# A change to a kernel

A Trainium2 kernel in Tile. Each change is traced through the code before it is run; then its result is given, and at the end why.

## The inputs

From the reference program:

~~~python
D_MODEL = 1024
BATCH = 1
SEQ = 128
DEPTH = 2
DEC_BATCH = 1
DEC_SEQ = 512
PAST_LEN = 256
GRID_W = 64
N_MIXERS = 3
N_ATTN = len(range(0, DEPTH, N_MIXERS))
N_REC = len(range(1, DEPTH, N_MIXERS))
N_FOUR = len(range(2, DEPTH, N_MIXERS))
ATTN_HEADS = 8
ATTN_DH = D_MODEL // ATTN_HEADS // 2
ATTN_DV = 2 * ATTN_DH
ROPE_THETA = 10000.0
Q_BLOCK = 128
REC_HEADS = 8
REC_DK = D_MODEL // REC_HEADS
REC_DV = D_MODEL // REC_HEADS
REC_CHUNK = 16
FOUR_GROUPS = 4
FOUR_DG = D_MODEL // FOUR_GROUPS
D_FF = ((8 * D_MODEL // 3 + 255) // 256) * 256
N_MOD = 6
EPS = 1e-6
kernel_name = 'hybrid_diffattn_hgrn2_fnet_prefix_dit_step'
F32 = jnp.float32
_drawn_inputs = setup_inputs
def setup_inputs(seed: int = 0) -> dict:
    key = jax.random.key(seed)
    ks = jax.random.split(key, 24)
    nrm = jax.random.normal
    d = D_MODEL
    return {
        'x_prompt': nrm(ks[0], (BATCH, SEQ, d), F32),
        'x_sample': nrm(ks[1], (DEC_BATCH, DEC_SEQ, d), F32),
        'cache_attn_k': nrm(ks[2], (DEC_BATCH, N_ATTN, PAST_LEN, ATTN_HEADS, 2, ATTN_DH), F32),
        'cache_attn_v': nrm(ks[3], (DEC_BATCH, N_ATTN, PAST_LEN, ATTN_HEADS, ATTN_DV), F32),
        'state_hgrn': 0.5 * nrm(ks[4], (DEC_BATCH, N_REC, 2, REC_HEADS, REC_DK, REC_DV), F32),
        'c': nrm(ks[5], (DEC_BATCH, d), F32),
        'c_ctx': nrm(ks[6], (d,), F32),
        'w_ada': nrm(ks[7], (DEPTH, d, N_MOD * d), F32) * d ** -0.5,
        'b_ada': 0.02 * nrm(ks[8], (DEPTH, N_MOD * d), F32),
        'g_norm_mix': 1.0 + 0.02 * nrm(ks[9], (DEPTH, d), F32),
        'g_norm_ffn': 1.0 + 0.02 * nrm(ks[10], (DEPTH, d), F32),
        'w_qkv_attn': nrm(ks[11], (N_ATTN, d, 3 * d), F32) * d ** -0.5,
        'lam_attn': 0.1 * nrm(ks[12], (N_ATTN, 4, ATTN_DH), F32),
        'g_subln_attn': 1.0 + 0.02 * nrm(ks[13], (N_ATTN, ATTN_DV), F32),
        'w_o_attn': nrm(ks[14], (N_ATTN, d, d), F32) * d ** -0.5,
        'w_in_rec': nrm(ks[15], (N_REC, d, 5 * d), F32) * d ** -0.5,
        'lb_logits_rec': 0.5 * nrm(ks[16], (2, DEPTH, REC_HEADS * REC_DK), F32),
        'g_out_rec': 1.0 + 0.02 * nrm(ks[17], (N_REC, REC_DV), F32),
        'w_o_rec': nrm(ks[18], (N_REC, d, d), F32) * d ** -0.5,
        'w_four': nrm(ks[19], (N_FOUR, d, d), F32) * d ** -0.5,
        'w_ffn_in': nrm(ks[20], (DEPTH, d, 2 * D_FF), F32) * d ** -0.5,
        'w_ffn_out': nrm(ks[21], (DEPTH, D_FF, d), F32) * D_FF ** -0.5,
        'g_final': 1.0 + 0.02 * nrm(ks[22], (d,), F32),
    }
def setup_inputs(seed=0):
    import zlib
    import numpy as np
    out = dict(_drawn_inputs(seed))
    spreads = {}
    factors = {'state_hgrn': 8.0,
     'g_norm_mix': 3.073,
     'g_norm_ffn': 3.06,
     'g_subln_attn': 4.652,
     'g_out_rec': 22.662,
     'g_final': 7.71,
     'cache_attn_k': 8.0,
     'cache_attn_v': 8.0}
    for name, (base, spread) in spreads.items():
        noise = np.random.default_rng([zlib.crc32(name.encode()), seed]).standard_normal(out[name].shape)
        drawn = base * np.exp(spread * noise) if base else spread * noise
        out[name] = jnp.asarray(drawn.astype(out[name].dtype))
    for name, factor in factors.items():
        out[name] = (out[name] * factor).astype(out[name].dtype)
    return out
~~~

## The kernel

This version passes the check below. Parts that the changes do not touch are left out, as marked.

~~~python
import math
from contextlib import ExitStack
from itertools import chain
import numpy as np
import concourse.bass as bass
import concourse.tile as tile
from concourse import mybir
from concourse.masks import make_identity
from concourse._compat import with_exitstack
F32 = mybir.dt.float32
F32R = mybir.dt.float32r
U8 = mybir.dt.uint8
AF = mybir.ActivationFunctionType
ALU = mybir.AluOpType
AX = mybir.AxisListType
PSUM = bass.MemoryType.PSUM
DRAM = bass.MemoryType.DRAM
P = 128
D = 1024
KT = D // P
NT = 5
TOK = NT * P
HTOK = TOK // 2
H = 8
DH = 64
NKV = 6
# ... lines 27 to 30 left out
LAM_INIT = 0.8 - 0.6 * math.exp(0.0)
FF_GROUPS = [(0, 8), (8, 15), (15, 22)]
@with_exitstack
def trunk_kernel(ctx: ExitStack, tc: tile.TileContext, I, O):
    nc = tc.nc
    cp = ctx.enter_context(tc.tile_pool(name="const", bufs=1))
    wp = ctx.enter_context(tc.tile_pool(name="weights", bufs=1))
    gp = ctx.enter_context(tc.tile_pool(name="acts", bufs=1))
    ps_now = {}
    def open_psum(sc, name, mm, tp):
        ps_now["pool"] = sc.enter_context(tc.tile_pool(name=name, bufs=1, space=PSUM, reuse_waits="tile"))
        ps_now["mm"], ps_now["tp"] = mm, tp
        return ps_now["pool"]
# ... lines 44 to 54 left out
    def matmul(*a, **k):
        in_order(nc.tensor.matmul(*a, **k))
    def transpose(*a, **k):
        in_order(nc.tensor.transpose(*a, **k))
    def mm_tile(shape, name):
        return ps_now["pool"].tile(shape, F32, name=name, tag="mm", bufs=ps_now["mm"])
    def tp_tile(shape, name):
        return ps_now["pool"].tile(shape, F32, name=name, tag="tp", bufs=ps_now["tp"])
    def xo_tile(name):
        return gp.tile([P, D], F32, name=name, tag="xo", bufs=5)
    ident = cp.tile([P, P], F32, name="ident")
    make_identity(nc, ident)
    mhalf = cp.tile([P, 8], F32, name="mhalf")
# ... lines 68 to 133 stand in the diff
            v = v.rearrange("p (a b) -> p a b", a=dims[0])
        elif len(dims) == 3:
            v = v.rearrange("p (a b c) -> p a b c", a=dims[0], b=dims[1])
        if len(dims) < 3:
            nc.sync.dma_start(out=v, in_=src)
        elif dims[0] <= dims[1]:
            for a in range(dims[0]):
                nc.sync.dma_start(out=v[:, a], in_=src[:, a])
        else:
            for b in range(dims[1]):
                nc.sync.dma_start(out=v[:, :, b], in_=src[:, :, b])
        return r[:, :n]
    def load_split(src, dims, lo_eng):
        r = load_raw(src, dims)
        n = r.shape[1]
        hi = wp.tile([P, 1024], F32R, name="wh", tag="wh", bufs=6)
        lo = wp.tile([P, 1024], F32R, name="wl", tag="wl", bufs=6)
# ... lines 151 to 164 stand in the diff
                matmul(
                    ps[32 * j : 32 * j + 32, :],
                    lhs,
                    r[:, 256 * j : 256 * j + 256],
                    start=(k == 0),
                    stop=(k == KT),
                )
            if k < KT:
# ... lines 173 to 178 stand in the diff
                    out=gdram[l, 0 if m == 2 else 1, :, 256 * j : 256 * j + 256], in_=R[32 * j : 32 * j + 2, :]
                )
        else:
            tp = tp_tile([P, 2 * P], "adatp")
            for i in range(2):
                transpose(tp[:, i * P : (i + 1) * P], R[:, i * P : (i + 1) * P], ident)
            w = {0: 0, 1: 1, 3: 2, 4: 3}[m]
            tv = tp.rearrange("p (i j c) -> p j i c", i=2, j=4)
            for g in range(2):
                dst = adaC[:, l, w, g, :].rearrange("p (j i) -> p j i", i=2)
# ... lines 189 to 195 stand in the diff
                        1.0,
                        vcol[:, o : o + KT].rearrange("p (j i) -> p j i", i=2),
# ... lines 198 to 217 stand in the diff
        return ss
    def sum_of(sq):
        if len(sq) > 1:
            nc.gpsimd.tensor_tensor(sq[1], sq[0], sq[1], ALU.add)
        return sq[-1]
    def region_tiles(pl):
        return (
# ... lines 225 to 293 stand in the diff
                QL = ap_.tile([P, 2, TOK], F32R, name="QL", tag="QL", bufs=2)
                V = ap_.tile([P, NKV + 1, 2, P], F32R, name="V", tag="V", bufs=2)
                heads[h] = (K, KP, QH, QL, V)
                def put_k(dst, src):
                    nc.scalar.activation(dst, src, AF.Copy)
                    nc.vector.tensor_tensor(dst[64:128], src[64:128], dst[64:128], ALU.subtract)
# ... lines 300 to 309 stand in the diff
                    n = 0
                    for k in range(KT):
                        wh, wl = (w[:, 384 * (k % 2) : 384 * (k % 2) + 384] for w in ch[k // 2])
                        for a, b in ((hT[0], wh), (hT[0], wl), (hT[1], wh)):
                            matmul(ps, a[:, k, ts_], b, start=(n == 0), stop=(n == 3 * KT - 1))
# ... lines 315 to 319 left out
                                ckd = ap_.tile([P, 2, 2, DH], F32, name="ckd", tag="ckd", bufs=2)
                                for dup in range(2):
                                    nc.sync.dma_start(out=ckd[:, :, dup, :], in_=ck[:, t, h])
                                cvr = ap_.tile([P, P], F32, name="cvr", tag="cvr", bufs=2)
# ... lines 324 to 336 left out
                        nkv_ = ap_.tile([P, 2 * P], F32, name="nkv", tag="nkv", bufs=1)
# ... lines 338 to 380 left out
            def scores(h, t):
                K, KP, QH, QL, V = heads[h]
# ... lines 383 to 387 left out
                rc = ap_.tile([P, 2], F32, name="rc", tag="rc", bufs=3)
                es = []
                for c in range(2):
                    S = psB.tile([P, 1024], F32, name="S", tag="S", bufs=2)
# ... lines 392 to 408 left out
            def turn(h, t, nkv, pd, rc, V):
                PH = ap_.tile([P, NKV, P], F32R, name="PH", tag="PH", bufs=1)
                PL = ap_.tile([P, NKV, P], F32R, name="PL", tag="PL", bufs=1)
                for c0 in range(0, nkv, 3):
                    m = min(3, nkv - c0)
                    tp = tp_tile([P, 3, P], "ptp")
                    for i in range(m):
                        transpose(tp[:, i, :], pd[:, (c0 + i) * P : (c0 + i + 1) * P], ident)
# ... lines 417 to 423 stand in the diff
                    vt = V[:, NKV if t == 0 else j].rearrange("p a d -> p (a d)")
                    for pp in (PH, PL):
                        matmul(ps, pp[:, j, :], vt, start=(n == 0), stop=(n == 2 * nkv - 1))
                        n += 1
                ol = ap_.tile([P, P], F32, name="ol", tag="ol", bufs=1)
                nc.scalar.activation(ol, ps[:, P:], AF.Copy)
                o = ap_.tile([P, P], F32, name="o", tag="o", bufs=2)
                nc.vector.tensor_tensor(o, ps[:, :P], ol, ALU.add)
# ... lines 432 to 480 stand in the diff
            psB = open_psum(sc, "psrec", 3, 1)
            wr = I["w_in_rec"][0].rearrange("(k p) (x h d) -> p k x h d", p=P, x=5, h=H)
            st = I["state_hgrn"][0, 0]
            heads = {}
            def view(X, off, *dims):
                return bass.AP(tensor=X.tensor, offset=X.offset + off, ap=[list(X.ap[0])] + [list(d) for d in dims])
            def project(h):
                CD = rp.tile([P, 2, TOK], F32, name="CD", tag="CD", bufs=2)
                Q2 = rp.tile([P, 2, TOK], F32, name="Q2", tag="Q2", bufs=2)
                F2 = rp.tile([P, 2, TOK], F32, name="F2", tag="F2", bufs=2)
                q = rp.tile([P, TOK], F32, name="q", tag="q", bufs=1)
                kd = rp.tile([P, TOK], F32, name="kd", tag="kd", bufs=1)
# ... lines 493 to 500 stand in the diff
                        hs = slice(half * HTOK, (half + 1) * HTOK)
                        n = 0
                        for k in range(KT):
                            if which == 2:
                                wh, wl = (w[:, P * k : P * k + P] for w in chb)
                            else:
                                c0 = 256 * (k % 4) + P * which
                                wh, wl = (w[:, c0 : c0 + P] for w in ch[k // 4])
# ... lines 509 to 517 left out
                        else:
# ... lines 519 to 522 left out
                            nc.vector.tensor_scalar(
                                view(CD, d * TOK + half * HTOK, [2, HTOK // 2], [1 + (1 - 2 * d) * TOK, 2]),
                                F2[:, d, hs].rearrange("p (a b) -> p a b", b=2),
                                -1.0,
                                1.0,
                                ALU.mult,
                                ALU.add,
                            )
# ... lines 531 to 537 stand in the diff
                    n = 0
                    for k in range(KT):
                        wh, wl = (w[:, 256 * (k % 4) : 256 * (k % 4) + 256] for w in cg[k // 4])
                        for a, b in ((hT[0], wh), (hT[0], wl), (hT[1], wh)):
                            matmul(ps, a[:, k, ts_], b, start=(n == 0), stop=(n == 3 * KT - 1))
                            n += 1
                        if k in (1, 3, 5):
                            yield
                    nc.scalar.activation(v[:, t], ps[:, :P], AF.Copy)
# ... lines 547 to 552 stand in the diff
                pa = psB.tile([P, 1024], F32, name="pa", tag="pa", bufs=2)
                for t in range(NT):
                    ts_ = slice(t * P, (t + 1) * P)
                    matmul(pa[:, ts_], kd[:, ts_], q[:, ts_], start=True, stop=True)
                nc.scalar.activation(A.rearrange("p t s -> p (t s)"), pa[:, :TOK], AF.Copy)
                S = {}
# ... lines 559 to 648 left out
                pos = psB.tile([P, 1024], F32, name="po", tag="pa", bufs=2)
                for t in range(NT):
# ... lines 651 to 653 left out
                    if t:
                        matmul(o, Q2[:, 1, ts_], S[0, t], start=False, stop=False)
                        matmul(o, Q2[:, 0, ts_], S[1, t], start=False, stop=True)
                    po[t] = o
                    jk = rp.tile([P, P], F32, name="jk", tag="jk", bufs=1)
                    nc.scalar.activation(jk, o, AF.Square, accum_out=ss[:, t : t + 1])
# ... lines 660 to 686 stand in the diff
            def ha_tile():
# ... lines 688 to 736 stand in the diff
                hs = slice(half * HTOK, (half + 1) * HTOK)
                pss = []
                for u in range(2):
                    ps = mm_tile([P, HTOK], "psgu")
# ... lines 741 to 759 left out
            for gi, (f0, f1) in enumerate(FF_GROUPS):
                gT = region_tiles(reg_o)
                if gi == 0:
                    first = [ffn_chunks(f) for f in (0, 1)]
                    for half in range(2):
                        for f in range(2):
                            ffn_in(f, first[f], gT, f, half)
                for f in range(max(f0, 2), f1):
# ... lines 768 to 774 stand in the diff
                    if last and half == 1:
                        if l == 0:
                            nxt = region_tiles(reg_h)
                            def after(t):
                                nc.sync.dma_start(out=xdram[t], in_=xs[t])
                                norm_after(t, 1, 0, nxt)
                        else:
# ... lines 782 to 785 left out
                            def after(t):
                                yt = xr_tile()
                                sq = [
                                    row_sumsq(xs[t][:, 512 * i : 512 * i + 512], yt[:, 512 * i : 512 * i + 512])
                                    for i in range(2)
                                ]
                                rs = rstd_of(sum_of(sq), 1, 1.0 / D)
                                nc.vector.scalar_tensor_tensor(yt, xs[t], rs, gf, ALU.mult, ALU.mult)
# ... lines 794 to 821 stand in the diff
    inv = (10000.0 ** (-np.arange(16, dtype=np.float64) / 16)).astype(np.float32)
    ang = (pos[:, :, None] * inv).astype(np.float32).astype(np.float64)
    cos, sin = np.cos(ang), np.sin(ang)
    c = np.stack([cos, cos], 2).reshape(512, 64)
    s = np.stack([-sin, sin], 2).reshape(512, 64)
    sc = np.array([0.125, 1.0])
    cos_tab = (c[:, None, :] * sc[None, :, None]).astype(np.float32)
    sin_tab = np.repeat(s[:, None, :] * sc[None, :, None], 2, axis=1).astype(np.float32)
    cos_tab = cos_tab.reshape(4, P, 2, 64).transpose(1, 0, 2, 3)
    sin_tab = sin_tab.reshape(4, P, 4, 64).transpose(1, 0, 2, 3)
# ... lines 832 to 835 left out
        same = (i[:, None] // (2 * w)) == (i[None, :] // (2 * w))
# ... lines 837 to 854 left out
def kernel(**inputs):
# ... lines 856 to 858 left out
    arrays, I, O = {}, {}, {}
# ... lines 860 to 863 left out
        I[name] = nc.dram_tensor(name, a.shape, mybir.dt.from_np(a.dtype), kind="ExternalInput").ap()
    for name, shape in _OUTS.items():
        O[name] = nc.dram_tensor(name, shape, F32, kind="ExternalOutput").ap()
# ... lines 867 to 876 left out
~~~

## The check

Each version is built for the chip and then run in the instruction-level simulator with its race detector on. The run must end, and the outputs must be finite and agree with the reference within bounds. A version can fail by a data race, a semaphore race, a deadlock, NaN or inf, wrong values, a read of memory that it has not written, or a refusal by the build. The simulator fills memory that was never written with NaN and refuses most reads of bytes that still belong to an earlier tile. Tile gives a tile its slot at its first write; tiles of one tag take their slots in the order in which the code first writes them, while other ready work may be reordered; a deadlock over slots is found when the kernel is built. The race detector takes semaphore waits and drains, with what follows from them, as order. Queue order serves between TensorE's matmuls and transposes, except in the row-tile case below; on another engine it does not order a compute instruction's write after an earlier compute instruction's read, whatever the distance. It also counts as data races, when nothing orders them, two engines on one PSUM bank and 32-partition quadrant, reads included; two matmuls from different row tiles of one tiling mode into one bank and quadrant; and two Pool instructions in which different Q7 cores both read or both write the same 16 partitions, the cores being counted from each operand's start partition. A wait on an engine's compute instruction covers its earlier compute instructions. Most reads of SBUF or PSUM bytes last written under another tensor's name are refused, padding included.

## Change 1, to the kernel above

~~~diff
--- before.py
+++ after.py
@@ -68,66 +68,37 @@
     nc.gpsimd.memset(mhalf, -0.5)
     ones_r = cp.tile([1, 32], F32, name="ones_r")
     nc.vector.memset(ones_r, 1.0)
-    vrows = xo_tile("vrows")[:, :P]
-    nc.vector.memset(vrows, 0.0)
-    nc.sync.dma_start(out=vrows[0:8], in_=I["c_ctx"].rearrange("(k p) -> k p", p=P))
-    nc.sync.dma_start(out=vrows[8:16], in_=I["c"][0].rearrange("(k p) -> k p", p=P))
-    nc.sync.dma_start(out=vrows[16:32], in_=I["g_norm_mix"].rearrange("l (k p) -> (l k) p", p=P))
-    nc.sync.dma_start(out=vrows[32:48], in_=I["g_norm_ffn"].rearrange("l (k p) -> (l k) p", p=P))
-    nc.sync.dma_start(out=vrows[48:80], in_=I["lb_logits_rec"].rearrange("a l (k p) -> (a l k) p", p=P))
-    nc.sync.dma_start(out=vrows[80:81], in_=I["g_subln_attn"])
-    nc.sync.dma_start(out=vrows[81:82], in_=I["g_out_rec"])
-    lamx = xo_tile("lamx")
-    lamt = lamx[:, : 4 * DH].rearrange("p (a d) -> p a d", a=4)
-    nc.sync.dma_start(
-        out=lamt.rearrange("p a d -> p (a d)"),
-        in_=I["lam_attn"].rearrange("o a d -> o (a d)").to_broadcast([P, 4 * DH]),
-    )
+    sc0 = ExitStack()
+    psB0 = open_psum(sc0, "psattn", 2, 2)
+    crows = xo_tile("crows")[:, :P]
+    nc.vector.memset(crows, 0.0)
+    nc.sync.dma_start(out=crows[0:8], in_=I["c_ctx"].rearrange("(k p) -> k p", p=P))
+    nc.sync.dma_start(out=crows[8:16], in_=I["c"][0].rearrange("(k p) -> k p", p=P))
+    psc = tp_tile([P, P], "psc")
+    transpose(psc, crows, ident)
+    cT = cp.tile([P, KT, 32], F32, name="cT")
+    nc.vector.memset(cT, 0.0)
+    nc.scalar.activation(cT[:, :, 0:2], psc[:, 0:16].rearrange("p (g k) -> p k g", g=2), AF.Silu)
+    def spare_slots():
+        while True:
+            for tag, n in (("wr", 3), ("wh", 6), ("wl", 6)):
+                for _ in range(n):
+                    yield tag, n
     cosT = cp.tile([P, 4, 2, DH], F32, name="cosT")
     sinT = cp.tile([P, 4, 4, DH], F32, name="sinT")
     masks = cp.tile([P, 7, P], U8, name="masks")
-    sc0 = ExitStack()
-    psB0 = open_psum(sc0, "psattn", 2, 2)
-    psv = tp_tile([P, P], "psv")
-    transpose(psv, vrows, ident)
-    vcol = cp.tile([P, 82], F32, name="vcol")
-    nc.vector.tensor_copy(vcol, psv[:, :82])
-    cT = cp.tile([P, KT, 32], F32, name="cT")
-    nc.vector.memset(cT, 0.0)
-    nc.scalar.activation(cT[:, :, 0:2], vcol[:, 0:16].rearrange("p (g k) -> p k g", g=2), AF.Silu)
-    gsub = cp.tile([P, 1], F32, name="gsub")
-    nc.vector.tensor_scalar(gsub, vcol[:, 80:81], 1.0 - LAM_INIT, None, ALU.mult)
-    gout = vcol[:, 81:82]
-    lamp = lamx[:, 512 : 512 + 2 * DH].rearrange("p (a d) -> p a d", a=2)
-    lv = lamt.rearrange("p (a b) d -> p a b d", b=2)
-    nc.vector.tensor_tensor(lamp, lv[:, :, 0, :], lv[:, :, 1, :], ALU.mult)
-    lams = cp.tile([P, 2], F32, name="lams")
-    nc.vector.tensor_reduce(lams, lamp, AX.X, ALU.add)
-    nc.scalar.activation(lams, lams, AF.Exp)
-    nlam = cp.tile([P, 1], F32, name="nlam")
-    nc.vector.tensor_tensor(nlam, lams[:, 1:2], lams[:, 0:1], ALU.subtract)
-    nc.vector.tensor_scalar(nlam, nlam, LAM_INIT, None, ALU.subtract)
-    lbv = vcol[:, 48:80].rearrange("p (a l k) -> p a l k", a=2, l=2)
-    lbm = cp.tile([P, 2, KT], F32, name="lbm")
-    nc.vector.tensor_tensor(lbm, lbv[:, :, 0, :], lbv[:, :, 1, :], ALU.max)
-    lbe = cp.tile([P, 2, 2, KT], F32, name="lbe")
-    for l in range(2):
-        nc.vector.tensor_tensor(lbe[:, l], lbv[:, :, l, :], lbm, ALU.subtract)
-    nc.scalar.activation(lbe, lbe, AF.Exp)
-    nc.vector.tensor_tensor(lbm, lbe[:, 0], lbe[:, 1], ALU.add)
-    nc.vector.reciprocal(lbm, lbm)
-    for l in range(2):
-        nc.vector.tensor_tensor(lbe[:, l], lbe[:, l], lbm, ALU.mult)
-    lb = cp.tile([P, 2, KT], F32, name="lb")
-    nc.vector.tensor_tensor(lb, lbe[:, 0], lbe[:, 1], ALU.add)
-    nc.vector.tensor_tensor(lb, lb, lbe[:, 0], ALU.subtract)
-    omlb = cp.tile([P, 2, KT], F32, name="omlb")
-    nc.vector.tensor_scalar(omlb, lb, -1.0, 1.0, ALU.mult, ALU.add)
     adaC = cp.tile([P, 2, 4, 2, KT], F32, name="adaC")
     gdram = dp.tile([2, 2, 2, D], F32, name="gdram")
     xdram = dp.tile([NT, P, D], F32, name="xdram")
-    def load_raw(src, dims):
-        r = wp.tile([P, 1024], F32, name="wr", tag="wr", bufs=3)
+    def drain(gen):
+        for _ in gen:
+            pass
+    def take(gen, n=1):
+        for _ in range(n):
+            next(gen, None)
+    def load_raw(src, dims, slots=None):
+        tag, n = next(slots) if slots else ("wr", 3)
+        r = wp.tile([P, 1024], F32, name="wr", tag=tag, bufs=n)
         n = int(np.prod(dims))
         v = r[:, :n]
         if len(dims) == 2:
@@ -151,14 +122,16 @@
         nc.scalar.activation(hi[:, :n], r, AF.Copy)
         lo_eng.tensor_tensor(lo[:, :n], r, hi[:, :n], ALU.subtract)
         return hi[:, :n], lo[:, :n]
-    def ada(l, m):
-        ps = mm_tile([P, 256], "psada")
+    def ada(l, m, ps=None, slots=None):
+        if ps is None:
+            ps = mm_tile([P, 256], "psada")
         for k in range(KT + 1):
             if k < KT:
-                r = load_raw(I["w_ada"][l, k * P : (k + 1) * P, m * D : (m + 1) * D], [D])
+                r = load_raw(I["w_ada"][l, k * P : (k + 1) * P, m * D : (m + 1) * D], [D], slots)
                 lhs = cT[:, k, :]
             else:
-                r = wp.tile([1, D], F32, name="brow", tag="wr", bufs=3)
+                tag, n = next(slots) if slots else ("wr", 3)
+                r = wp.tile([1, D], F32, name="brow", tag=tag, bufs=n)
                 nc.sync.dma_start(out=r, in_=I["b_ada"][l : l + 1, m * D : (m + 1) * D])
                 lhs = ones_r
             for j in range(4):
@@ -173,6 +146,9 @@
                 yield
         R = cp.tile([P, 256], F32, name="adaR", tag="adaR", bufs=1)
         nc.scalar.activation(R, ps, AF.Copy)
+        ada_put(l, m, R)
+        yield
+    def ada_put(l, m, R):
         if m in (2, 5):
             for j in range(4):
                 nc.sync.dma_start(
@@ -189,7 +165,7 @@
                 if m in (0, 3):
                     nc.vector.tensor_copy(dst, tv[:, :, :, g])
                 else:
-                    o = (16 if m == 1 else 32) + KT * l
+                    o = (0 if m == 1 else 16) + KT * l
                     nc.vector.scalar_tensor_tensor(
                         dst,
                         tv[:, :, :, g],
@@ -198,20 +174,106 @@
                         ALU.add,
                         ALU.mult,
                     )
-        yield
-    def load_gates(pl, l, gi):
+    def load_gates(gate_tile, l, gi):
         out = []
         for g in range(2):
-            t = pl.tile([P, D], F32, name="gate", tag="gate", bufs=2)
+            t = gate_tile()
             nc.sync.dma_start(out=t, in_=gdram[l, gi, g : g + 1, :].to_broadcast([P, D]))
             out.append(t)
         return out
+    def ada_parts(l, m):
+        R = cp.tile([P, 256], F32, name="adaR", tag="adaR", bufs=1)
+        steps = [(cT[:, k, :], I["w_ada"][l, k * P : (k + 1) * P, m * D : (m + 1) * D], P) for k in range(KT)]
+        steps.append((ones_r, I["b_ada"][l : l + 1, m * D : (m + 1) * D], 1))
+        for i in range(0, len(steps), 3):
+            raw = []
+            for lhs, src, n in steps[i : i + 3]:
+                r = wp.tile([n, D], F32, name="ar", tag="wr", bufs=3)
+                nc.sync.dma_start(out=r, in_=src)
+                raw.append((lhs, r))
+            yield
+            ps = mm_tile([P, 256], "psada")
+            for k, (lhs, r) in enumerate(raw):
+                for j in range(4):
+                    matmul(
+                        ps[32 * j : 32 * j + 32, :],
+                        lhs,
+                        r[:, 256 * j : 256 * j + 256],
+                        start=(k == 0),
+                        stop=(k == len(raw) - 1),
+                    )
+            if i == 0:
+                nc.scalar.activation(R, ps, AF.Copy)
+            else:
+                nc.vector.tensor_tensor(R, R, ps, ALU.add)
+            yield
+        ada_put(l, m, R)
+        yield
+    def ada_units(sets, ps=None, slots=None):
+        for l, m in sets:
+            yield from ada(l, m, ps, slots)
+    ada0 = psB0.tile([P, 1024], F32, name="ada0", tag="S", bufs=2)
+    slots = spare_slots()
+    first = ada_units([(0, 0)], ada0[:, 0:256], slots)
+    take(first, 4)
+    vrows = xo_tile("vrows")[:, :P]
+    nc.vector.memset(vrows, 0.0)
+    nc.sync.dma_start(out=vrows[0:16], in_=I["g_norm_mix"].rearrange("l (k p) -> (l k) p", p=P))
+    nc.sync.dma_start(out=vrows[16:32], in_=I["g_norm_ffn"].rearrange("l (k p) -> (l k) p", p=P))
+    nc.sync.dma_start(out=vrows[32:64], in_=I["lb_logits_rec"].rearrange("a l (k p) -> (a l k) p", p=P))
+    nc.sync.dma_start(out=vrows[64:65], in_=I["g_subln_attn"])
+    nc.sync.dma_start(out=vrows[65:66], in_=I["g_out_rec"])
+    lamx = xo_tile("lamx")
+    lamt = lamx[:, : 4 * DH].rearrange("p (a d) -> p a d", a=4)
+    nc.sync.dma_start(
+        out=lamt.rearrange("p a d -> p (a d)"),
+        in_=I["lam_attn"].rearrange("o a d -> o (a d)").to_broadcast([P, 4 * DH]),
+    )
+    psv = tp_tile([P, P], "psv")
+    transpose(psv, vrows, ident)
+    vcol = cp.tile([P, 66], F32, name="vcol")
+    nc.vector.tensor_copy(vcol, psv[:, :66])
+    drain(first)
+    gsub = cp.tile([P, 1], F32, name="gsub")
+    nc.vector.tensor_scalar(gsub, vcol[:, 64:65], 1.0 - LAM_INIT, None, ALU.mult)
+    gout = vcol[:, 65:66]
+    lamp = lamx[:, 512 : 512 + 2 * DH].rearrange("p (a d) -> p a d", a=2)
+    lv = lamt.rearrange("p (a b) d -> p a b d", b=2)
+    nc.vector.tensor_tensor(lamp, lv[:, :, 0, :], lv[:, :, 1, :], ALU.mult)
+    lams = cp.tile([P, 2], F32, name="lams")
+    nc.vector.tensor_reduce(lams, lamp, AX.X, ALU.add)
+    nc.scalar.activation(lams, lams, AF.Exp)
+    nlam = cp.tile([P, 1], F32, name="nlam")
+    nc.vector.tensor_tensor(nlam, lams[:, 1:2], lams[:, 0:1], ALU.subtract)
+    nc.vector.tensor_scalar(nlam, nlam, LAM_INIT, None, ALU.subtract)
+    lbv = vcol[:, 32:64].rearrange("p (a l k) -> p a l k", a=2, l=2)
+    lbm = cp.tile([P, 2, KT], F32, name="lbm")
+    nc.vector.tensor_tensor(lbm, lbv[:, :, 0, :], lbv[:, :, 1, :], ALU.max)
+    lbe = cp.tile([P, 2, 2, KT], F32, name="lbe")
+    for l in range(2):
+        nc.vector.tensor_tensor(lbe[:, l], lbv[:, :, l, :], lbm, ALU.subtract)
+    nc.scalar.activation(lbe, lbe, AF.Exp)
+    nc.vector.tensor_tensor(lbm, lbe[:, 0], lbe[:, 1], ALU.add)
+    nc.vector.reciprocal(lbm, lbm)
+    for l in range(2):
+        nc.vector.tensor_tensor(lbe[:, l], lbe[:, l], lbm, ALU.mult)
+    lb = cp.tile([P, 2, KT], F32, name="lb")
+    nc.vector.tensor_tensor(lb, lbe[:, 0], lbe[:, 1], ALU.add)
+    nc.vector.tensor_tensor(lb, lb, lbe[:, 0], ALU.subtract)
+    omlb = cp.tile([P, 2, KT], F32, name="omlb")
+    nc.vector.tensor_scalar(omlb, lb, -1.0, 1.0, ALU.mult, ALU.add)
     def rstd_of(ss, n, scale):
         ms = cp.tile([P, 8], F32, name="ms", tag="ms", bufs=3)
         nc.gpsimd.tensor_scalar(ms[:, :n], ss, scale, EPS, ALU.mult, ALU.add)
         rs = cp.tile([P, 8], F32, name="rs", tag="rs", bufs=3)
         nc.gpsimd.tensor_tensor(rs[:, :n], ms[:, :n], mhalf[:, :n], ALU.pow)
         return rs[:, :n]
+    def x_in(t):
+        return I["x_prompt"][0] if t == 0 else I["x_sample"][0, (t - 1) * P : t * P, :]
+    def load_x(xload, t):
+        xt = xo_tile("x")
+        nc.sync.dma_start(out=xt, in_=xload(t))
+        return xt
     def row_sumsq(xt, scratch):
         ss = cp.tile([P, 1], F32, name="nss", tag="nss", bufs=4)
         nc.scalar.activation(scratch, xt, AF.Square, accum_out=ss)
@@ -225,69 +287,102 @@
             pl.tile([P, KT, TOK], F32R, name="Thi", tag="Thi", bufs=1),
             pl.tile([P, KT, TOK], F32R, name="Tlo", tag="Tlo", bufs=1),
         )
+    def turn_x(xr, hf, tp=None):
+        if tp is None:
+            tp = tp_tile([P, 4, P], "ntp")
+        for i in range(4):
+            k = 4 * hf + i
+            transpose(tp[:, i, :], xr[:, k * P : (k + 1) * P], ident)
+        return tp
     def norm_to_hT(sq, xt, xr, ha_tile, t, l, which, hT):
-        g = 0 if t == 0 else 1
         rs = rstd_of(sum_of(sq), 1, 1.0 / D)
         nc.vector.tensor_scalar(xr, xt, rs, None, ALU.mult)
+        turned_to_hT(xr, ha_tile, t, l, which, hT)
+    def turned_to_hT(xr, ha_tile, t, l, which, hT, tps=None, eng=None):
+        g = 0 if t == 0 else 1
         ts_ = slice(t * P, (t + 1) * P)
         for hf in range(2):
-            tp = tp_tile([P, 4, P], "ntp")
-            for i in range(4):
-                k = 4 * hf + i
-                transpose(tp[:, i, :], xr[:, k * P : (k + 1) * P], ident)
+            tp = tps[hf] if tps else turn_x(xr, hf)
             ks = slice(4 * hf, 4 * hf + 4)
             ha = ha_tile()
             a = adaC[:, l, 2 * which + 1, g, ks].unsqueeze(2).to_broadcast([P, 4, P])
             b = adaC[:, l, 2 * which, g, ks].unsqueeze(2).to_broadcast([P, 4, P])
             nc.vector.tensor_tensor(ha, tp, a, ALU.mult)
-            nc.gpsimd.tensor_tensor(ha, ha, b, ALU.add)
+            (eng or nc.gpsimd).tensor_tensor(ha, ha, b, ALU.add)
             nc.scalar.activation(hT[0][:, ks, ts_], ha, AF.Copy)
             nc.vector.tensor_tensor(hT[1][:, ks, ts_], ha, hT[0][:, ks, ts_], ALU.subtract)
-    def drain(gen):
-        for _ in gen:
-            pass
-    def take(gen, n=1):
-        for _ in range(n):
-            next(gen, None)
-    def ada_units(sets):
-        for l, m in sets:
-            yield from ada(l, m)
-    def put_oT(oT, o_tiles, h0, h1, t, gcol):
+    def put_oT(oT, src, h0, h1, t, gcol):
         ts_ = slice(t * P, (t + 1) * P)
         tp = tp_tile([P, 4, P], "otp")
         n = h1 - h0
         for i in range(n):
-            transpose(tp[:, i, :], o_tiles[t][:, (h0 + i) * P : (h0 + i + 1) * P], ident)
+            transpose(tp[:, i, :], src[:, i * P : (i + 1) * P], ident)
         nc.scalar.activation(oT[0][:, h0:h1, ts_], tp[:, :n], AF.Copy, scale=gcol)
         nc.vector.scalar_tensor_tensor(
             oT[1][:, h0:h1, ts_], tp[:, :n], gcol, oT[0][:, h0:h1, ts_], ALU.mult, ALU.subtract
         )
     def oT_units(oT, o_tiles, gcol):
         for t in range(NT):
-            put_oT(oT, o_tiles, 0, 4, t, gcol)
+            put_oT(oT, o_tiles[t][:, : 4 * P], 0, 4, t, gcol)
             yield
-            put_oT(oT, o_tiles, 4, H - 1, t, gcol)
+            put_oT(oT, o_tiles[t][:, 4 * P : 7 * P], 4, H - 1, t, gcol)
             yield
-    def attention(regA, hT, o_tiles, psB):
+    def w_chunks(w, k0, nk, half, lo_eng):
+        wv = w.rearrange("(k p) n -> p k n", p=P)
+        out = []
+        for k in range(0, nk, 2):
+            m = min(2, nk - k)
+            out.append(load_split(wv[:, k0 + k : k0 + k + m, 512 * half : 512 * half + 512], [m, 512], lo_eng))
+        return out
+    def row_products(ps, actT, chunks, ks, t):
+        ts_ = slice(t * P, (t + 1) * P)
+        for k in ks:
+            wh, wl = (w[:, 512 * (k % 2) : 512 * (k % 2) + 512] for w in chunks[k // 2])
+            for i, (a, b) in enumerate(((actT[0], wh), (actT[0], wl), (actT[1], wh))):
+                matmul(ps, a[:, k, ts_], b, start=(k == ks[0] and i == 0), stop=(k == ks[-1] and i == 2))
+            yield k
+    def part_units(oT, chunks, half, xs, xload, gates, xc_tile):
+        cs = slice(512 * half, 512 * half + 512)
+        for t in range(NT):
+            xc = xc_tile()
+            nc.sync.dma_start(out=xc, in_=xload(t)[:, cs])
+            ps = mm_tile([P, 512], "psr")
+            for k in row_products(ps, oT, chunks, range(H - 1), t):
+                if k % 2:
+                    yield
+            nc.vector.tensor_tensor(xs[t][:, cs], ps, gates[0 if t == 0 else 1][:, cs], ALU.mult)
+            nc.gpsimd.tensor_tensor(xs[t][:, cs], xs[t][:, cs], xc, ALU.add)
+            yield
+    def attention(regA, hT, o_tiles, psB, xs0):
         with ExitStack() as sc:
             ap_ = sc.enter_context(tc.tile_pool(name="attn", bufs=1, reuse_waits="tile"))
             def rows_tile(shape=(P, 2, 2, 2, DH)):
                 return ap_.tile(list(shape), F32, name="rows", tag="rows", bufs=2)
-            for t in range(NT):
-                xt, xr = xo_tile("x0"), xo_tile("xr0")
-                nc.sync.dma_start(
-                    out=xt, in_=I["x_prompt"][0] if t == 0 else I["x_sample"][0, (t - 1) * P : t * P, :]
-                )
-                norm_to_hT([row_sumsq(xt, xr)], xt, xr, lambda: rows_tile((P, 4, P)), t, 0, 0, hT)
             wq = I["w_qkv_attn"][0].rearrange("(k p) (x h d) -> p k x h d", p=P, x=3, h=H)
             ck = I["cache_attn_k"][0, 0].rearrange("(t p) h c d -> p t h c d", p=P)
             cv = I["cache_attn_v"][0, 0].rearrange("(t p) h d -> p t h d", p=P)
             heads = {}
             late = []
-            def run_late():
-                while late:
-                    late.pop(0)()
-            def project(h):
+            def early_tile():
+                return ap_.tile([P, 4, P], F32, name="early", tag="e", bufs=3)
+            def unit_rows(t):
+                if t >= len(xs0):
+                    xs0.append(load_x(x_in, t))
+                xt = xs0[t]
+                sq = [
+                    row_sumsq(xt[:, 512 * i : 512 * i + 512], early_tile().rearrange("p a b -> p (a b)"))
+                    for i in range(2)
+                ]
+                rs = rstd_of(sum_of(sq), 1, 1.0 / D)
+                nc.vector.tensor_scalar(xt, xt, rs, None, ALU.mult)
+            def to_hT(t, tps=None, eng=None):
+                turned_to_hT(xs0[t], early_tile, t, 0, 0, hT, tps, eng)
+            def load_qkv(h):
+                return [
+                    load_split(wq[:, 2 * c : 2 * c + 2, :, h, :], [2, 3, P], nc.gpsimd if h else nc.vector)
+                    for c in range(4)
+                ]
+            def project(h, ch=None):
                 K = ap_.tile([P, 2, NKV, P], F32R, name="K", tag="K", bufs=2)
                 KP = ap_.tile([P, 2, P], F32R, name="KP", tag="KP", bufs=2)
                 QH = ap_.tile([P, 2, TOK], F32R, name="QH", tag="QH", bufs=2)
@@ -300,10 +395,7 @@
                 def put_v(i, src, eng):
                     nc.scalar.activation(V[:, i, 0, :], src, AF.Copy)
                     eng.tensor_tensor(V[:, i, 1, :], src, V[:, i, 0, :], ALU.subtract)
-                ch = [
-                    load_split(wq[:, 2 * c : 2 * c + 2, :, h, :], [2, 3, P], nc.gpsimd if h else nc.vector)
-                    for c in range(4)
-                ]
+                ch = ch or load_qkv(h)
                 for t in range(NT):
                     ts_ = slice(t * P, (t + 1) * P)
                     ps = mm_tile([P, 3 * P], "psqkv")
@@ -417,7 +509,8 @@
                     nc.scalar.activation(PH[:, c0 : c0 + m], tp[:, :m], AF.Copy)
                     nc.vector.tensor_tensor(PL[:, c0 : c0 + m], tp[:, :m], PH[:, c0 : c0 + m], ALU.subtract)
                 return PH, PL
-            def values(h, t, nkv, pd, rc, V, PH, PL):
+            def values(h, t, nkv, pd, rc, V, PH, PL, dst=None):
+                dst = o_tiles[t][:, h * P : (h + 1) * P] if dst is None else dst
                 ps = mm_tile([P, 2 * P], "pso")
                 n = 0
                 for j in range(nkv):
@@ -432,49 +525,90 @@
                 ss = ap_.tile([P, 1], F32, name="oss", tag="oss", bufs=2)
                 nc.scalar.activation(ol, o, AF.Square, scale=rc[:, 0:1], accum_out=ss)
                 rs = rstd_of(ss, 1, 1.0 / P)
-                nc.vector.tensor_scalar(
-                    o_tiles[t][:, h * P : (h + 1) * P], o, rc[:, 0:1], rs, ALU.mult, ALU.mult
-                )
-            o_tiles.extend(xo_tile("orow") for _ in range(NT))
-            for _ in project(0):
+                nc.vector.tensor_scalar(dst, o, rc[:, 0:1], rs, ALU.mult, ALU.mult)
+            mods = ada_units([(0, 1)], ada0[:, 512:768], slots)
+            unit_rows(0)
+            wide = psB.tile([P, 1024], F32, name="wide", tag="S", bufs=2).rearrange("p (h i s) -> p h i s", h=2, i=4)
+            tps = [turn_x(xs0[0], hf, wide[:, hf]) for hf in range(2)]
+            drain(mods)
+            ch = load_qkv(0)
+            unit_rows(1)
+            tps1 = [turn_x(xs0[1], hf, mm_tile([P, 4, P], "ntp")) for hf in range(2)]
+            to_hT(0, tps, nc.vector)
+            to_hT(1, tps1)
+            nc.sync.dma_start(out=cosT, in_=I["cos_tab"])
+            nc.sync.dma_start(out=sinT, in_=I["sin_tab"])
+            mods = ada_units([(0, 2)], ada0[:, 256:512])
+            for i, _ in enumerate(project(0, ch)):
+                if i % 4 == 0 and i // 4 + 2 < NT:
+                    unit_rows(i // 4 + 2)
+                if i % 4 == 1 and i // 4 + 2 < NT:
+                    to_hT(i // 4 + 2)
+                if i >= 4:
+                    take(mods)
                 if len(late) > 1:
                     late.pop(0)()
+            drain(mods)
+            o_tiles.extend(xo_tile("orow") for _ in range(NT))
             pend = None
-            oT = None
-            for h in range(H):
-                if h < H - 1:
-                    fill, n = project(h + 1), 1
-                else:
-                    oT = region_tiles(regA)
-                    fill = chain(
-                        ada_units([(0, 2)]), oT_units(oT, o_tiles, gsub), ada_units([(0, 3), (0, 4), (0, 5)])
-                    )
-                    n = 3
+            pe["strict"] = True
+            mods = chain(ada_parts(0, 3), ada_parts(0, 4))
+            for h in range(H - 1):
+                fill = project(h + 1)
                 for t in range(NT):
-                    pe["strict"] = h < H - 1
-                    if t == 0 and h == 0:
-                        run_late()
                     cur = scores(h, t)
                     rows_ready = late[:]
                     late.clear()
-                    take(fill, 2 * n)
+                    take(fill, 2)
                     if pend is not None:
                         pt = turn(*pend)
-                    take(fill, 2 * n)
+                    if t in (1, 3) and h:
+                        take(mods)
+                    take(fill, 2)
                     for fn in rows_ready:
                         fn()
                     if pend is not None:
                         values(*pend, *pt)
                     pend = cur
-                if h < H - 1:
-                    drain(fill)
+                drain(fill)
+            for fn in late:
+                fn()
+            drain(mods)
+            h = H - 1
+            oT = region_tiles(regA)
+            tags = iter(("K", "QH"))
+            gates = load_gates(lambda: ap_.tile([P, D], F32, name="gate", tag=next(tags), bufs=2), 0, 0)
+            w = I["w_o_attn"][0]
+            chunks = [w_chunks(w, 0, KT, half, nc.gpsimd) for half in range(2)]
+            o7 = ap_.tile([P, NT, P], F32, name="o7", tag="QL", bufs=2)
+            fill = chain(
+                oT_units(oT, o_tiles, gsub),
+                *(
+                    part_units(oT, chunks[half], half, o_tiles, x_in, gates, lambda: rows_tile((P, 512)))
+                    for half in range(2)
+                ),
+            )
+            for t in range(NT):
+                cur = scores(h, t)
+                take(fill, 4)
+                pt = turn(*pend)
+                if t >= 2:
+                    put_oT(oT, o7[:, t - 2], h, H, t - 2, gsub)
+                take(fill, 3)
+                if t == 0:
+                    values(*pend, *pt)
+                else:
+                    values(*pend, *pt, dst=o7[:, t - 1])
+                pend = cur
+            take(fill, 4)
             pt = turn(*pend)
+            put_oT(oT, o7[:, NT - 2], h, H, NT - 2, gsub)
+            take(fill, 3)
+            values(*pend, *pt, dst=o7[:, NT - 1])
             pe["strict"] = False
-            values(*pend, *pt)
             drain(fill)
-            for t in range(NT):
-                put_oT(oT, o_tiles, H - 1, H, t, gsub)
-            return oT
+            put_oT(oT, o7[:, NT - 1], h, H, NT - 1, gsub)
+            return oT, [c[3] for c in chunks]
     def hgrn(regB, hT, o_tiles):
         with ExitStack() as sc:
             rp = sc.enter_context(tc.tile_pool(name="rec", bufs=1, reuse_waits="tile"))
@@ -493,8 +627,9 @@
                 v = rp.tile([P, NT, P], F32, name="v", tag="v", bufs=2)
                 gt = rp.tile([P, NT, P], F32, name="gt", tag="gt", bufs=3)
                 heads[h] = (CD, Q2, F2, q, kd, v, gt)
-                ch = [load_split(wr[:, 4 * c : 4 * c + 4, 0:4:3, h, :], [4, 2, P], nc.gpsimd) for c in range(2)]
-                chb = load_split(wr[:, :, 4, h, :], [8, P], nc.gpsimd)
+                lo_eng = nc.gpsimd if h else nc.vector
+                ch = [load_split(wr[:, 4 * c : 4 * c + 4, 0:4:3, h, :], [4, 2, P], lo_eng) for c in range(2)]
+                chb = load_split(wr[:, :, 4, h, :], [8, P], lo_eng)
                 for which in range(3):
                     for half in range(2):
                         ps = mm_tile([P, HTOK], "psf")
@@ -531,7 +666,7 @@
                             nc.vector.tensor_tensor(Q2[:, 1 - d, hs], q[:, hs], F2[:, d, hs], ALU.mult)
                         yield
                 nc.gpsimd.tensor_tensor(kd, CD[:, 0], CD[:, 1], ALU.add)
-                cg = [load_split(wr[:, 4 * c : 4 * c + 4, 1:3, h, :], [4, 2, P], nc.gpsimd) for c in range(2)]
+                cg = [load_split(wr[:, 4 * c : 4 * c + 4, 1:3, h, :], [4, 2, P], lo_eng) for c in range(2)]
                 for t in range(NT):
                     ts_ = slice(t * P, (t + 1) * P)
                     ps = mm_tile([P, 2 * P], "psvg")
@@ -547,6 +682,7 @@
                     nc.scalar.activation(gt[:, t], ps[:, P:], AF.Sigmoid)
                     nc.vector.tensor_tensor(gt[:, t], ps[:, P:], gt[:, t], ALU.mult)
                     yield
+            o7 = rp.tile([P, NT, P], F32, name="o7", tag="gt", bufs=3)
             def core(h):
                 CD, Q2, F2, q, kd, v, gt = heads.pop(h)
                 A = rp.tile([P, NT, P], F32, name="A", tag="A", bufs=1)
@@ -660,27 +796,44 @@
                     yield 1
                 rs = rstd_of(ss, NT, 1.0 / P)
                 for t in range(NT):
-                    nc.vector.scalar_tensor_tensor(
-                        o_tiles[t][:, hs], po[t], rs[:, t : t + 1], gt[:, t], ALU.mult, ALU.mult
-                    )
+                    dst = o_tiles[t][:, hs] if h < H - 1 else o7[:, t]
+                    nc.vector.scalar_tensor_tensor(dst, po[t], rs[:, t : t + 1], gt[:, t], ALU.mult, ALU.mult)
             o_tiles.extend(xo_tile("orow") for _ in range(NT))
             drain(project(0))
-            oT = None
-            for h in range(H):
-                if h < H - 1:
-                    fill = project(h + 1)
-                else:
-                    oT = region_tiles(regB)
-                    fill = chain(oT_units(oT, o_tiles, gout), ada_units([(1, 2), (1, 3), (1, 4), (1, 5)]))
-                pe["strict"] = h < H - 1
+            pe["strict"] = True
+            for h in range(H - 1):
+                fill = project(h + 1)
                 for n in core(h):
                     take(fill, n)
                 drain(fill)
+            oT = region_tiles(regB)
+            tags = iter(("CD", "Q2"))
+            gates = load_gates(lambda: rp.tile([P, D], F32, name="gate", tag=next(tags), bufs=2), 1, 0)
+            w = I["w_o_rec"][0]
+            chunks = [w_chunks(w, 0, KT, half, nc.gpsimd) for half in range(2)]
+            fill = chain(
+                oT_units(oT, o_tiles, gout),
+                *(
+                    part_units(
+                        oT,
+                        chunks[half],
+                        half,
+                        o_tiles,
+                        lambda t: xdram[t],
+                        gates,
+                        lambda: rp.tile([P, 512], F32, name="xc", tag="xc", bufs=2),
+                    )
+                    for half in range(2)
+                ),
+            )
+            for n in core(H - 1):
+                take(fill, n)
             pe["strict"] = False
+            drain(fill)
             for t in range(NT):
-                put_oT(oT, o_tiles, H - 1, H, t, gout)
-            return oT
-    def out_and_ffn(l, oT, reg_o, reg_h, w_o, xload):
+                put_oT(oT, o7[:, t], H - 1, H, t, gout)
+            return oT, [c[3] for c in chunks]
+    def out_and_ffn(l, oT, w7, xs, reg_o, reg_h):
         with ExitStack() as sc:
             fp = sc.enter_context(tc.tile_pool(name=f"ffn{l}", bufs=1, reuse_waits="tile"))
             open_psum(sc, f"psffn{l}", 6, 2)
@@ -688,49 +841,36 @@
                 return fp.tile([P, 4, P], F32, name="ha", tag="ha", bufs=2)
             def xr_tile():
                 return fp.tile([P, D], F32, name="xr", tag="xr", bufs=2)
-            def rows_out(actT, chunks, nk, xs, gates, half, after):
+            def gate_tile():
+                return fp.tile([P, D], F32, name="gate", tag="gate", bufs=2)
+            def add_rows(ps, t, half, gates):
                 cs = slice(512 * half, 512 * half + 512)
+                tmp = fp.tile([P, 512], F32, name="rtmp", tag="rtmp", bufs=2)
+                nc.vector.tensor_tensor(tmp, ps, gates[0 if t == 0 else 1][:, cs], ALU.mult)
+                nc.vector.tensor_tensor(xs[t][:, cs], xs[t][:, cs], tmp, ALU.add)
+            def rows_out(actT, chunks, nk, gates, half, after):
                 for t in range(NT):
-                    ts_ = slice(t * P, (t + 1) * P)
                     ps = mm_tile([P, 512], "psr")
-                    n = 0
-                    for k in range(nk):
-                        wh, wl = (w[:, 512 * (k % 2) : 512 * (k % 2) + 512] for w in chunks[k // 2])
-                        for a, b in ((actT[0], wh), (actT[0], wl), (actT[1], wh)):
-                            matmul(ps, a[:, k, ts_], b, start=(n == 0), stop=(n == 3 * nk - 1))
-                            n += 1
-                    tmp = fp.tile([P, 512], F32, name="rtmp", tag="rtmp", bufs=2)
-                    nc.vector.tensor_tensor(tmp, ps, gates[0 if t == 0 else 1][:, cs], ALU.mult)
-                    nc.vector.tensor_tensor(xs[t][:, cs], xs[t][:, cs], tmp, ALU.add)
+                    drain(row_products(ps, actT, chunks, range(nk), t))
+                    add_rows(ps, t, half, gates)
                     if after is not None:
                         after(t)
-            def w_chunks(w, k0, nk, half):
-                wv = w.rearrange("(k p) n -> p k n", p=P)
-                out = []
-                for k in range(0, nk, 2):
-                    m = min(2, nk - k)
-                    out.append(
-                        load_split(wv[:, k0 + k : k0 + k + m, 512 * half : 512 * half + 512], [m, 512], nc.vector)
-                    )
-                return out
-            gates = load_gates(fp, l, 0)
-            xs = []
-            for t in range(NT):
-                xt = xo_tile("x")
-                nc.sync.dma_start(out=xt, in_=xload(t))
-                xs.append(xt)
             hT = region_tiles(reg_h)
             def norm_after(t, l_, which, dst):
                 xr = xr_tile()
                 sq = [row_sumsq(xs[t][:, 512 * i : 512 * i + 512], xr[:, 512 * i : 512 * i + 512]) for i in range(2)]
                 norm_to_hT(sq, xs[t], xr, ha_tile, t, l_, which, dst)
-            rows_out(oT, w_chunks(w_o, 0, KT, 0), KT, xs, gates, 0, None)
-            rows_out(
-                oT, w_chunks(w_o, 0, KT, 1), KT, xs, gates, 1,
-                lambda t: norm_after(t, l, 1, hT),
-            )
-            fill = ada_units([(1, 0), (1, 1)] if l == 0 else [])
-            gates = load_gates(fp, l, 1)
+            gates = load_gates(gate_tile, l, 0)
+            for t in range(NT):
+                for half in range(2):
+                    ps = mm_tile([P, 512], "psr")
+                    drain(row_products(ps, oT, [w7[half]] * 4, range(H - 1, H), t))
+                    add_rows(ps, t, half, gates)
+                norm_after(t, l, 1, hT)
+            fill = ada_units([(0, 5), (1, 0), (1, 1), (1, 2), (1, 3), (1, 4), (1, 5)] if l == 0 else [])
+            if l == 0:
+                mtmp = load_raw(I["lvl_masks"], [7, P])
+                nc.gpsimd.tensor_copy(masks.rearrange("p l s -> p (l s)"), mtmp)
             wi = I["w_ffn_in"][l].rearrange("(k p) (u n) -> p k u n", p=P, u=2)
             nxt = None
             def ffn_in(f, ch, gT, i, half):
@@ -768,7 +908,9 @@
                     ch = ffn_chunks(f)
                     for half in range(2):
                         ffn_in(f, ch, gT, f - f0, half)
-                        take(fill)
+                        take(fill, 2)
+                    if f == 6:
+                        gates = load_gates(gate_tile, l, 1)
                 last = gi == len(FF_GROUPS) - 1
                 for half in range(2):
                     after = None
@@ -794,28 +936,22 @@
                                 nc.sync.dma_start(
                                     out=O["y_p"] if t == 0 else O["y_s"][(t - 1) * P : t * P, :], in_=yt
                                 )
-                    rows_out(gT, w_chunks(I["w_ffn_out"][l], f0, f1 - f0, half), f1 - f0, xs, gates, half, after)
+                    chunks = w_chunks(I["w_ffn_out"][l], f0, f1 - f0, half, nc.vector)
+                    rows_out(gT, chunks, f1 - f0, gates, half, after)
             return nxt
-    nc.sync.dma_start(out=cosT, in_=I["cos_tab"])
-    nc.sync.dma_start(out=sinT, in_=I["sin_tab"])
-    mtmp = xo_tile("mtmp")
-    nc.sync.dma_start(out=mtmp[:, : 7 * P], in_=I["lvl_masks"].rearrange("p l s -> p (l s)"))
-    nc.vector.tensor_copy(masks.rearrange("p l s -> p (l s)"), mtmp[:, : 7 * P])
-    drain(ada_units([(0, 0), (0, 1)]))
-    x_in = lambda t: I["x_prompt"][0] if t == 0 else I["x_sample"][0, (t - 1) * P : t * P, :]
     with ExitStack() as s_b:
         with ExitStack() as s_a:
             regA = s_a.enter_context(tc.tile_pool(name="regA", bufs=1, side="left"))
             o_tiles = []
-            oT = attention(regA, region_tiles(regA), o_tiles, psB0)
+            oT, w7 = attention(regA, region_tiles(regA), o_tiles, psB0, [])
             sc0.close()
             regB = s_b.enter_context(tc.tile_pool(name="regB", bufs=1, side="right", reuse_waits="tile"))
-            hT = out_and_ffn(0, oT, regA, regB, I["w_o_attn"][0], x_in)
+            hT = out_and_ffn(0, oT, w7, o_tiles, regA, regB)
         o_tiles = []
-        oT = hgrn(regB, hT, o_tiles)
+        oT, w7 = hgrn(regB, hT, o_tiles)
         with ExitStack() as s_a:
             regA = s_a.enter_context(tc.tile_pool(name="regA2", bufs=1, side="left", reuse_waits="tile"))
-            out_and_ffn(1, oT, regB, regA, I["w_o_rec"][0], lambda t: xdram[t])
+            out_and_ffn(1, oT, w7, o_tiles, regB, regA)
 def _tables():
     n = np.arange(512)
     pos = np.stack([n // GRID_W, n % GRID_W], 1).astype(np.float32)
~~~

### Trace

1. The hunks in order:
- Prologue: `crows` takes an "xo" slot; `psB0` opens earlier; `cT` comes from `psc`; `spare_slots` cycles over wr/wh/wl.
- `load_raw` and `ada`: optional slot source and optional PSUM target.
- `ada_put` is split out; `vcol` offsets move down by 16.
- New `ada_parts` (three "wr" tiles per group, "mm" PSUM, "adaR"); `ada0` in tag "S".
- `turned_to_hT`, `put_oT`, `w_chunks`, `row_products` and `part_units` are new or reshaped.
- Attention: rows in `xs0`, `early` tiles, `ada_parts` mixed into heads 1 to 6, and head 7 combined with the output product, using `o7` in tag "QL" and gates in "K" and "QH".
- hgrn: the same for head 7, with `o7` in tag "gt", gates in "CD" and "Q2".
- `out_and_ffn`: only k=7 remains there; more ada units; masks loaded there; gates reloaded at f == 6.

2. `vcol` offsets. The rows are now g_norm_mix 0-15, g_norm_ffn 16-31, lb 32-63, subln 64, out 65. `o = (0 if m == 1 else 16) + KT * l`, `lbv = vcol[:, 32:64]`, `vcol[:, 64:65]` and `vcol[:, 65:66]` agree with them. `cT` reads `psc[:, 0:16]` as two groups of eight, matching the rows of `crows`. `first` takes 4 units before `vcol` exists, but it is m=0, whose `ada_put` branch only copies.

3. "xo", bufs=5. The order is crows, vrows, lamx, x0, x1, x2, x3, x4, then five orow. x2 reuses crows, which is read only by its transpose. x3 reuses vrows and x4 reuses lamx, whose readers are all traced before attention. The orow tiles are written after the last `to_hT`. The tag flows.

4. `ada0` is [P,1024] fp32, two banks. m=0 uses columns 0:256 and m=2 uses 256:512, both in bank 0; m=1 uses 512:768 in bank 1. Would the first_mm of m=2 clear live bits of m=0? `drain(first)` finishes m=0 and its copy to R before m=2 is traced, and the group never accumulates again. `wide` takes the other "S" slot. The S tiles of `scores` follow `drain(mods)`, so both slots can be released.

5. `slots`. (0,0) takes nine tiles and (0,1) nine more, cycling 3 wr, 6 wh, 6 wl. Each raw tile is consumed by the matmuls of its own step, before the next k. No tile is held across another first write of its tag.

6. `ada_parts` is different. It writes three tiles, `r = wp.tile([n, D], F32, name="ar", tag="wr", bufs=3)`, then yields, and only the following step traces the matmuls that read them. Between the two steps every "wr" slot is occupied. Does any other "wr" tile get its first write in that gap?

7. Count the steps of one generator. There are nine entries in `steps`, so i = 0, 3, 6. Advance 1: load; 2: matmuls and R; 3: load; 4: matmuls; 5: load; 6: matmuls; 7: `ada_put(l, m, R)` and the last yield. Seven advances, an odd number. Advance 8 ends `ada_parts(0, 3)`, and `chain` enters `ada_parts(0, 4)` within the same `next`, which loads its first three tiles and yields.

8. Place the advances with `if t in (1, 3) and h: take(mods)`:
- h=1: t=1 is 1 (load), t=3 is 2 (matmuls).
- h=2: 3 and 4. h=3: 5 and 6. Each load is consumed two row tiles later, in the same head.
- h=4: t=1 is 7 (put), t=3 is 8 (load of three ar tiles).
- h=5: t=1 is 9 (their matmuls).
So the parity flips at h=4, and the load crosses from head 4 to head 5.

9. What is traced between 8 and 9? The rest of h=4, then `drain(fill)` for project(5), then h=5: `fill = project(h + 1)`, which is project(6). At t=0, `scores(5, 0)` and `take(fill, 2)` start it. It runs `ch = ch or load_qkv(h)`, four calls of `load_split`, each with a `load_raw` whose slots argument is absent, so `("wr", 3)`. The first of them needs a "wr" slot, and all three belong to the ar tiles of (0,4). For the earlier heads the project loads also fall at t=0, but there the ar tiles had been consumed at the previous t=3.

10. Can the ar tiles be released first? Their readers are the matmuls of advance 9, into `ps = mm_tile([P, 256], "psada")`. Project(6) has four advances traced before that at h=5 t=0 (`take(fill, 2)` twice), and `take(fill, 2)` again at t=1 before `take(mods)`. Those include `ps = mm_tile([P, 3 * P], "psqkv")` and its matmuls. First writes within tag "mm" happen in code order, so psada cannot be placed before those psqkv tiles. The psqkv matmuls read `wh`/`wl`, which `load_split` derives from the raw "wr" tile. That raw tile waits for an ar slot, and the ar slot waits for the psada matmuls. This is a closed cycle.

11. Could reordering break it? `pe["strict"] = True` is set before this loop, and `in_order` wraps every matmul; its body is left out, yet the same-tag order on "mm" suffices by itself. `load_raw` cannot borrow another tag here. A fourth "wr" slot does not exist, as every use says bufs=3. The earlier code had no `ada_parts`, so it never held a raw tile over another load. The cycle is static and does not depend on timing.

12. Remaining places, briefly. Head 7: `oT_units` reads t=4 of `o_tiles` only at t=1, after `values` of head 6, t=4, is traced at t=0. `part_units` overwrites `o_tiles` after all oT units. A psr tile spans at most four advances, and one `pso` fits beside it with two "mm" slots. At most, `o7[:, t - 2]` is read after `values` wrote it at the previous t. hgrn's `o7` takes one of the three "gt" slots, first written in `core(7)`, when the gt tiles of heads 0 to 6 are finished. Masks are loaded before hgrn begins. `gates` of layer index 1 are loaded at f == 6, before the first `rows_out`, and (0,5) needs about ten fill advances; the head f 2 to 6 gives twenty, so its gdram rows are written first.

13. Weighing: no race or value fault was found ahead of the slot cycle. Three ar tiles of `ada_parts(0, 4)` hold all "wr" slots across the start of project(6), whose matmuls must precede the only readers that free them. The forecast is a deadlock over slots, reported while the kernel is built.

Verdict before the run: it deadlocks (chance of passing: 4 in 100).

### Result

The version deadlocked.

~~~text
DeadlockException: Deadlock detected!
Tile wr_3594 (needed by I-3595, InstDMACopy from kernel.py::112) is waiting for a slot of tag 'wr' (without tag= or offset=, a tile's tag is its name) of pool 'weights' (bufs=3); all of that tag's slots are held by ar_3406, ar_3408, ar_3410.
Tile cvr_4213 (needed by I-4214, InstDMACopy from kernel.py::416) is waiting for a slot of tag 'cvr' (without tag= or offset=, a tile's tag is its name) of pool 'attn' (bufs=2); all of that tag's slots are held by cvr_3638, cvr_3754.
Tile V_3593 (needed by I-3645, InstActivation from kernel.py::396) is waiting for a slot of tag 'V' (without tag= or offset=, a tile's tag is its name) of pool 'attn' (bufs=2); all of that tag's slots are held by V_2451, V_3026.
Tile ckd_4210 (needed by I-4211, InstDMACopy from kernel.py::414) is waiting for a slot of tag 'ckd' (without tag= or offset=, a tile's tag is its name) of pool 'attn' (bufs=2); all of that tag's slots are held by ckd_3635, ckd_3751.
If the tiles on a line above must be live at the same time, raise bufs= for their tag or give some of them another tag.
  line 1003, in kernel: with tile.TileContext(nc, schedule_with_timeline_sim=True) as tc:
~~~

## Trying a fix

Steps 7 to 10 found it: `ar_3406`, `ar_3408` and `ar_3410` are the tiles of `ada_parts(0, 4)` loaded at h=4, t=3, and `wr_3594` is project(6)'s first raw tile. The odd advance comes from `yield` after `ada_put`; dropping it keeps every load and its matmuls within one head.

~~~diff
--- before.py
+++ after.py
@@ -209,5 +209,4 @@
             yield
         ada_put(l, m, R)
-        yield
     def ada_units(sets, ps=None, slots=None):
         for l, m in sets:
~~~

Advance 7 now puts (0,3) and loads for (0,4) at h=4, t=1; advance 8 runs their matmuls at t=3. Advances 9 to 12 fall likewise in heads 5 and 6, and `drain(mods)` makes the last put. No `ar` tile lives across a t=0 load. The single `adaR` slot still passes in order, and no tile is added. The new head-7 path, hgrn and feed-forward were never reached by a finished build, so a hidden second fault is the main risk. Chance of passing: 77 in 100.

The patched version passed the check.

The run confirms the count in the cause, and that the unreached code the forecast worried about passes the check, though the patched version was not run on a chip. It cures the fault: each load of `ada_parts` in the loop is traced in the same head as its matmuls, two row tiles ahead of them. It gives up only a separate advance between the put of (0,3) and the next load. The schedule of `take(mods)` would be another place to mend.

## Why change 1 failed

Tiles of one tag are first written in code order, and a slot is freed only after the readers of its tile. That rule is the builder's, and the message shows its effect. Before the change `ada` traced each raw tile's matmuls before its `yield`, so no generator held a "wr" tile whose readers were still untraced while another load of that tag began.

On a chip. The build stops while the instructions are being ordered, so no program exists and nothing reaches a chip.

The trace in hindsight. The trace's forecast was right, and the cause is the one reported. Steps 7, 8 and 10 decided it. Step 10 holds on the printed lines: from `ch = ch or load_qkv(h)` to the first `psqkv` matmul there is no `yield`. Step 11 named the left-out body of `in_order` but did not need it. The accesses that step 12 cleared lay behind the stopped build; they stand unchanged in the patched version, which passed. Step 12 misnames the gates loaded at `f == 6`: in `load_gates(gate_tile, l, 1)` the 1 is `gi`, the gate index, and the layer is `l`.

To carry over. When a generator holds slots of a shared tag across a yield, count its advances per unit against the takes per loop trip, through the `chain` boundary, and check whether another tile of the tag, first written between the load and its readers, finds no free slot while those readers wait for work that needs that tile.
